# A change to a kernel

A Trainium2 kernel in Tile. Each change is traced through the code before it is run; then its result is given, and at the end why.

## The reference

~~~python
import jax, jax.numpy as jnp
from jax import lax
import numpy as np
D_MODEL = 1024
BATCH = 1
SEQ = 512
DEPTH = 2
CHUNK = 64
N_EVEN = (DEPTH + 1) // 2
N_ODD = DEPTH // 2
EPS = 1e-6
POOL_WINDOWS = (2, 4, 8, 16)
POOL_GROUP = D_MODEL // 8
POOL_WIDTH = POOL_GROUP * len(POOL_WINDOWS)
SC_WIDTH = D_MODEL // 2
SC_GROUPS = 8
CONV_WIDTH = 3
AB_IN = POOL_WIDTH + 3 * SC_WIDTH
AB_OUT = POOL_WIDTH + SC_WIDTH
GLA_HEADS = 4
GLA_DK = D_MODEL // 2
GLA_DV = D_MODEL
GLA_HK = GLA_DK // GLA_HEADS
GLA_HV = GLA_DV // GLA_HEADS
GLA_RANK = 16
GLA_TAU = 16.0
GLA_IN = 2 * GLA_DK + 2 * GLA_DV + GLA_RANK
D_FF = 2816
kernel_name = "hybrid_pool_shortconv_gla_convffn"
def rmsnorm(x, g):
    xf = x.astype(jnp.float32)
    y = xf * lax.rsqrt(jnp.mean(xf * xf, axis=-1, keepdims=True) + EPS)
    return (y * g.astype(jnp.float32)).astype(x.dtype)
def causal_dwconv(u, w, b):
    k = w.shape[0]
    s = u.shape[1]
    up = jnp.pad(u, ((0, 0), (k - 1, 0), (0, 0)))
    y = b
    for i in range(k):
        y = y + up[:, i:i + s] * w[i]
    return y
def pool_mixer(u, w, b, scale):
    bsz, s, _ = u.shape
    t = jnp.arange(1, s + 1, dtype=jnp.float32)[None, :, None]
    uf = u.astype(jnp.float32)
    outs = []
    for gi, win in enumerate(POOL_WINDOWS):
        ug = uf[..., gi * POOL_GROUP:(gi + 1) * POOL_GROUP]
        c = jnp.cumsum(ug, axis=1)
        c_lag = jnp.pad(c, ((0, 0), (win, 0), (0, 0)))[:, :s]
        mean = (c - c_lag) / jnp.minimum(t, float(win))
        outs.append(mean - ug)
    p = jnp.stack(outs, axis=2).astype(u.dtype)
    y = jnp.einsum('bsgc,gcd->bsgd', p, w).reshape(bsz, s, POOL_WIDTH) + b
    return y * scale
def gla_mixer(h, w_g2, b_g, norm_g):
    bsz, s, _ = h.shape
    f32 = jnp.float32
    q, k, v, r, gl = jnp.split(h, [GLA_DK, 2 * GLA_DK, 2 * GLA_DK + GLA_DV, 2 * GLA_DK + 2 * GLA_DV], axis=-1)
    g = jax.nn.log_sigmoid((gl @ w_g2 + b_g).astype(f32)) / GLA_TAU
    n = s // CHUNK
    def heads(t, hd):
        return t.astype(f32).reshape(bsz, n, CHUNK, GLA_HEADS, hd).transpose(0, 3, 1, 2, 4)
    q = heads(q, GLA_HK) * (GLA_HK ** -0.5)
    k = heads(k, GLA_HK)
    v = heads(v, GLA_HV)
    bcum = jnp.cumsum(heads(g, GLA_HK), axis=3)
    b_last = bcum[:, :, :, -1:]
    q_in = q * jnp.exp(bcum)
    k_in = k * jnp.exp(-bcum)
    mask = jnp.tril(jnp.ones((CHUNK, CHUNK), dtype=bool))
    att = jnp.where(mask, jnp.einsum('bhnlk,bhnmk->bhnlm', q_in, k_in), 0.0)
    o_intra = jnp.einsum('bhnlm,bhnmv->bhnlv', att, v)
    kv = jnp.einsum('bhnlk,bhnlv->bhnkv', k * jnp.exp(b_last - bcum), v)
    decay = jnp.exp(b_last[:, :, :, 0])
    def step(state, inp):
        kv_n, d_n = inp
        return d_n[..., None] * state + kv_n, state
    init = jnp.zeros((bsz, GLA_HEADS, GLA_HK, GLA_HV), f32)
    _, states = lax.scan(step, init, (jnp.moveaxis(kv, 2, 0), jnp.moveaxis(decay, 2, 0)))
    states = jnp.moveaxis(states, 0, 2)
    o = o_intra + jnp.einsum('bhnlk,bhnkv->bhnlv', q_in, states)
    o = o.transpose(0, 2, 3, 1, 4).reshape(bsz, s, GLA_HEADS, GLA_HV)
    o = o * lax.rsqrt(jnp.mean(o * o, axis=-1, keepdims=True) + EPS) * norm_g.astype(f32)
    o = o.reshape(bsz, s, GLA_DV) * jax.nn.silu(r.astype(f32))
    return o.astype(h.dtype)
def conv_ffn(h, w_up, conv_w, conv_b, w_down):
    u, v = jnp.split(h @ w_up, 2, axis=-1)
    u = causal_dwconv(u, conv_w, conv_b)
    return (jax.nn.gelu(u, approximate=False) * v) @ w_down
def setup_inputs(seed: int = 0) -> dict:
    key = jax.random.key(seed)
    ks = jax.random.split(key, 24)
    nrm = jax.random.normal
    f = jnp.float32
    return {
        "x": nrm(ks[0], (BATCH, SEQ, D_MODEL), f),
        "mix_norm": 1.0 + 0.02 * nrm(ks[1], (DEPTH, D_MODEL), f),
        "ffn_norm": 1.0 + 0.02 * nrm(ks[2], (DEPTH, D_MODEL), f),
        "ab_w_in": nrm(ks[3], (N_EVEN, D_MODEL, AB_IN), f) * D_MODEL ** -0.5,
        "pool_w": nrm(ks[4], (N_EVEN, len(POOL_WINDOWS), POOL_GROUP, POOL_GROUP), f) * POOL_GROUP ** -0.5,
        "pool_b": 0.02 * nrm(ks[5], (N_EVEN, POOL_WIDTH), f),
        "pool_scale": 1.0 + 0.02 * nrm(ks[6], (N_EVEN, POOL_WIDTH), f),
        "sc_conv_w": nrm(ks[7], (N_EVEN, CONV_WIDTH, SC_WIDTH), f) * CONV_WIDTH ** -0.5,
        "sc_conv_b": 0.02 * nrm(ks[8], (N_EVEN, SC_WIDTH), f),
        "ab_w_out": nrm(ks[9], (N_EVEN, AB_OUT, D_MODEL), f) * AB_OUT ** -0.5,
        "gla_w_in": nrm(ks[10], (N_ODD, D_MODEL, GLA_IN), f) * D_MODEL ** -0.5,
        "gla_w_g2": nrm(ks[11], (N_ODD, GLA_RANK, GLA_DK), f) * GLA_RANK ** -0.5,
        "gla_b_g": 0.1 * nrm(ks[12], (N_ODD, GLA_DK), f),
        "gla_norm": 1.0 + 0.02 * nrm(ks[13], (N_ODD, GLA_HV), f),
        "gla_w_out": nrm(ks[14], (N_ODD, GLA_DV, D_MODEL), f) * GLA_DV ** -0.5,
        "ffn_w_up": nrm(ks[15], (DEPTH, D_MODEL, 2 * D_FF), f) * D_MODEL ** -0.5,
        "ffn_conv_w": nrm(ks[16], (DEPTH, CONV_WIDTH, D_FF), f) * CONV_WIDTH ** -0.5,
        "ffn_conv_b": 0.02 * nrm(ks[17], (DEPTH, D_FF), f),
        "ffn_w_down": nrm(ks[18], (DEPTH, D_FF, D_MODEL), f) * D_FF ** -0.5,
        "final_norm": 1.0 + 0.02 * nrm(ks[19], (D_MODEL,), f),
    }
def reference(x, mix_norm, ffn_norm, ab_w_in, pool_w, pool_b, pool_scale, sc_conv_w, sc_conv_b,
              ab_w_out, gla_w_in, gla_w_g2, gla_b_g, gla_norm, gla_w_out, ffn_w_up, ffn_conv_w,
              ffn_conv_b, ffn_w_down, final_norm):
    for l in range(DEPTH):
        hn = rmsnorm(x, mix_norm[l])
        i = l // 2
        if l % 2 == 0:
            h = hn @ ab_w_in[i]
            pu, sb, sc, sx = jnp.split(h, [POOL_WIDTH, POOL_WIDTH + SC_WIDTH, POOL_WIDTH + 2 * SC_WIDTH], axis=-1)
            ya = pool_mixer(pu, pool_w[i], pool_b[i], pool_scale[i])
            yb = sb * causal_dwconv(sc * sx, sc_conv_w[i], sc_conv_b[i])
            y = jnp.concatenate([ya, yb], axis=-1) @ ab_w_out[i]
        else:
            y = gla_mixer(hn @ gla_w_in[i], gla_w_g2[i], gla_b_g[i], gla_norm[i]) @ gla_w_out[i]
        x = x + y
        x = x + conv_ffn(rmsnorm(x, ffn_norm[l]), ffn_w_up[l], ffn_conv_w[l], ffn_conv_b[l], ffn_w_down[l])
    return rmsnorm(x, final_norm)
_drawn_inputs = setup_inputs
def setup_inputs(seed=0):
    import zlib
    import numpy as np
    out = dict(_drawn_inputs(seed))
    spreads = {}
    factors = {'ffn_norm': 2.883,
     'pool_b': 3.753,
     'pool_scale': 4.369,
     'sc_conv_b': 4.108,
     'gla_b_g': 3.266,
     'gla_norm': 6.956,
     'ffn_conv_b': 4.32,
     'final_norm': 2.848}
    for name, (base, spread) in spreads.items():
        noise = np.random.default_rng([zlib.crc32(name.encode()), seed]).standard_normal(out[name].shape)
        drawn = base * np.exp(spread * noise) if base else spread * noise
        out[name] = __import__('jax').numpy.asarray(drawn.astype(out[name].dtype))
    for name, factor in factors.items():
        out[name] = (out[name] * factor).astype(out[name].dtype)
    return out
~~~

## The kernel

This version passes the check below. Parts that the changes do not touch are left out, as marked.

~~~python
from contextlib import ExitStack
import concourse.bass as bass
import concourse.tile as tile
from concourse import mybir
from concourse._compat import with_exitstack
F32 = mybir.dt.float32
F32R = mybir.dt.float32r
I32 = mybir.dt.int32
RSQRT_BITS = float(0x5F3759DF)
AF = mybir.ActivationFunctionType
ALU = mybir.AluOpType
P = 128
T = 512
D = 1024
KD = D // P
# ... lines 16 to 18 left out
CHUNK = 64
NCH = T // CHUNK
NTT = T // P
HEADS = 4
EPS = 1e-6
# ... lines 24 to 28 left out
WBLK = 1024
WPITCH = WBLK + 64
SKEW = 19
# ... lines 32 to 35 left out
H = T // 2
HK = KD // 2
QUARTER = HK * P
TILE_ORDER = (0, 4, 1, 5, 2, 6, 3, 7)
UNIT = 1.364
MM = 0.2272
PAIR = 7 * UNIT
PLAIN = 8 * UNIT
NORM = 0.46
PE_AT = {"p1": 0, "p2": 1, "p6": 3, "p5": 5, "p7": 6, "p4": 9, "p3": 11}
LEFT = {
    "p1": ("a1", 0), "p2": ("a1", 1), "p6": ("s2", 0), "p5": ("s31p", 1), "p7": ("s31p", 0), "p4": ("a2", 1),
    "p3": ("a2", 0),
}
DOWN_SEVEN = ("p1", "p2", "p6", "p5", "p7", "p3", "p4")
PE_AT_FIRST = {"p1": 0, "p2": 1, "p3": 2, "p6": 3, "p5": 4, "p7": 7, "p4": 9}
PE_AT_LAST = {"p1": 0, "p2": 1, "p6": 3, "p5": 5, "p7": 6, "p3": 7, "p4": 8}
HD = HK + 2
NPLAIN = NF - 2 * HD
DOWN_K = (5, 5)
DOWN_AT = (0, 5)
EXTRA = 2 * P
DOWN_UNIT = UNIT * HD / HK
EXTRA_AT = {"a1": (0, 0), "s31p": (0, 2), "s2": (1, 0), "a2": (1, 1)}
DOWN_LEFT = [NPLAIN + i for i in range(HK)] + [NF - 4, NF - 3]
DOWN_RIGHT = [NPLAIN + HK + i for i in range(HK)] + [NF - 2, NF - 1]
NDOWN = 4
VLOW = (1.6, 1.6, 1.6, 1.6)
ROWS = (1.6, 0.6, 3.6)
SILU = 5.6
ROOT = 2.2
L31 = (-1.4, -1.4)
# ... lines 68 to 73 stand in the diff
_n = 0
for _name, _w in (
    ("mix0", 8), ("mix1", 8), ("ffn0", 8), ("ffn1", 8), ("fin", 8),
    ("pool_b", 4), ("pool_scale", 4), ("sc_w", 12), ("sc_b", 4),
    ("b_g", 4), ("gnorm", 2),
    ("fw0", 66), ("fw1", 66), ("fb0", 22), ("fb1", 22),
):
    COLS[_name] = _n
    _n += _w
NCOLS = _n
@with_exitstack
def trunk_kernel(ctx, tc, xT, cols, w_first, w_lead, w_ab, w_pool, w_abo, w_vg, w_qk, w_r, w_g2, w_go, w_up, w_dn, w_ds, w_de, out):
    nc = tc.nc
    V, S, G, PE = nc.vector, nc.scalar, nc.gpsimd, nc.tensor
    cp = ctx.enter_context(tc.tile_pool(name="cp", bufs=1))
    big = ctx.enter_context(tc.tile_pool(name="big", bufs=NBIG))
    wp = ctx.enter_context(tc.tile_pool(name="wp", bufs=3))
    wsp = ctx.enter_context(tc.tile_pool(name="wsp", bufs=4))
    hp = ctx.enter_context(tc.tile_pool(name="hp", bufs=2))
    sp = ctx.enter_context(tc.tile_pool(name="sp", bufs=2))
    ps = ctx.enter_context(tc.tile_pool(name="ps", bufs=8, space=bass.MemoryType.PSUM))
    def slot(dt=F32, name="s"):
        return big.tile([P, T], dt, tag="s", name=name)
    stage = {}
    def open_stage(name, bufs=NSIDE):
        if "stack" in stage:
            stage["stack"].close()
        stage["stack"] = ctx.enter_context(ExitStack())
        stage[name] = stage["stack"].enter_context(tc.tile_pool(name=name, bufs=bufs))
    def side(dt=F32, name="s"):
        return stage["side"].tile([P, T], dt, tag="s", name=name)
    open_stage("side")
    def half(name):
        return hp.tile([P, H], F32, tag="h", name=name)
    def bank(name="ps"):
        return ps.tile([P, T], F32, tag="ps", name=name)
    xall = cp.tile([P, KD * T], F32, tag="x", name="xall")
    x3 = xall.rearrange("p (k t) -> p k t", k=KD)
# ... lines 112 to 115 left out
    def col(name, i=0):
        c = COLS[name] + i
        return colt[:, c : c + 1]
    gains = cp.tile([P, KD], F32, tag="gains", name="gains")
    lead = []
    def lead_load(k0, k1):
        raw = wp.tile([P, WBLK], F32, tag="raw", name="raw_lead")[:, : (k1 - k0) * T]
        src = w_lead[k0 - 1 : k1 - 1].rearrange("k p n -> p k n")
# ... lines 124 to 127 left out
    first = wp.tile([P, WBLK], F32, tag="raw", name="raw_lead")[:, : T + KD]
# ... lines 129 to 146 left out
    ones = cp.tile([P, P], F32, tag="ones", name="ones")
# ... lines 148 to 150 left out
    warm_in = sp.tile([P, 1], F32, tag="warm", name="warm_in", bufs=1)
    S.activation(warm_in, ones[:, 0:1], AF.Abs_reciprocal_sqrt)
    warm = ps.tile([P, T], F32, tag="ps", name="warm")
# ... lines 154 to 157 left out
    eps_t = cp.tile([P, 1], F32, tag="eps", name="eps_t")
# ... lines 159 to 161 left out
    ident = cp.tile([P, P], F32, tag="ident", name="ident")
# ... lines 163 to 167 left out
    def f32(ap):
        return ap.bitcast(F32)
# ... lines 170 to 173 left out
        yield from ((j, k0, kt) for k0, kt in zip(DOWN_AT, DOWN_K) for j in range(4))
        yield from ((j, k0, kt) for j in range(4, KD) for k0, kt in zip(DOWN_AT, DOWN_K))
# ... lines 176 to 193 left out
    order = weight_order()
    ready = []
    loads = []
    fetched = [0]
    def fetch_steps():
# ... lines 199 to 202 left out
        raw = wp.tile([P, WBLK], F32, tag="raw", name="raw")[:, :m]
        loads.append(nc.sync.dma_start(raw, src).ins)
        parts = []
        def high():
            parts.append(wsp.tile([P, WPITCH], F32R, tag="hi", name="hi")[:, h0 : h0 + m])
            S.activation(parts[0], raw, AF.Copy)
        def low():
            parts.append(wsp.tile([P, WPITCH], F32R, tag="lo", name="lo")[:, h0 : h0 + m])
            V.tensor_tensor(parts[1], raw, f32(parts[0]), ALU.subtract)
            ready.append([t.rearrange("p (k n) -> p k n", k=kt) for t in parts])
        return high, low
    def fetch():
        high, low = fetch_steps()
        high()
        low()
    def ensure(n):
        while fetched[0] < n:
            fetch()
    def weights():
        while len(ready) <= AHEAD and fetched[0] < NBLOCKS:
            fetch()
        return ready.pop(0)
    pending = []
    done = [0]
    def after(n, fn):
        pending.append((done[0] + n, fn))
# ... lines 229 to 231 left out
        for p in due:
            pending.remove(p)
        for p in due:
            p[1]()
    def accumulate(out, wh, wl, ah, al, first=True, last=True, step=None, cut=0, loose=False, each=None):
        n = len(ah)
        if cut:
            accumulate(out, wh, wl, ah[:cut], al[:cut], first, False)
            accumulate(out, wh[:, cut:, :], wl[:, cut:, :], ah[cut:], al[cut:], False, last)
            return
# ... lines 242 to 248 stand in the diff
                    each()
            if step:
                step()
    def project(rhs_h, rhs_l, fl, advance=True, cut=0):
        h, l = weights()
        o = bank(fl)
        accumulate(o, h, l, rhs_h, rhs_l, cut=cut)
        if advance:
            tick()
        return o
    def pre_split(k, gname):
        done = S.activation(xh[k], x[k], AF.Copy, scale=col(gname, k))
        V.scalar_tensor_tensor(xl[k], x[k], col(gname, k), f32(xh[k]), ALU.mult, ALU.subtract)
        return done.ins
    def square_acc(k, acc, ts=slice(0, T), queued=False):
        if k == 0 and ts.start == 0:
            S.activation(acc[:, ts], x[0][:, ts], AF.Square)
            return
        sq = slot(name="sq")
        S.activation(sq[:, ts], x[k][:, ts], AF.Square)
        if queued:
            G.dma_start(acc, sq, accum_op=ALU.add)
        else:
            V.tensor_tensor(acc[:, ts], acc[:, ts], sq[:, ts], ALU.add)
    def rsqrt_small(dst, ssum, n, width, between=None):
        v = sp.tile([P, n], F32, tag=f"v{n}", name="v")
        V.tensor_scalar(v, ssum, 1.0 / width, EPS, ALU.mult, ALU.add)
        y = sp.tile([P, n], F32, tag=f"y{n}", name="y")
        S.activation(y, ssum, AF.Abs_reciprocal_sqrt, bias=eps_t, scale=1.0 / width)
# ... lines 278 to 283 left out
    def norm_wide(acc, width, name="rs"):
        ah, al = slot(F32R, "nh"), slot(F32R, "nl")
        y, t, rs = slot(name="ny"), slot(name="nt"), slot(name=name)
        b = []
        def totals():
            b.append(bank("ss"))
            PE.matmul(b[0], ones_r, ah, start=True, stop=False)
            PE.matmul(b[0], ones_r, al, start=False, stop=True)
# ... lines 292 to 301 left out
    def spread_small(y, n):
        b = bank("bc")[:, : n * P]
        for c in range(n):
            PE.matmul(
                b[:, c * P : (c + 1) * P], y[:, c : c + 1].broadcast_to([P, P]), ident, start=True, stop=True
            )
        return b
    def sums(acc, c0=0, n=NTT):
# ... lines 310 to 313 left out
    def norm_rows(acc, first, second):
        y4 = sp.tile([P, NTT], F32, tag="y4", name="y4")
        rs = slot(name="rs")
# ... lines 317 to 320 left out
        acc = []
# ... lines 322 to 333 left out
    def scaled(o, rs, tag):
# ... lines 335 to 337 left out
    lo_t, hi_t = slice(0, H), slice(H, T)
    k1, k2 = range(HK), range(HK, KD)
    def mix_parts(i, gname, minus_gain):
        m = {}
        def scale():
# ... lines 343 to 350 left out
        def sums():
# ... lines 352 to 358 left out
        def high():
            m["h"] = {}
            for n in (1, 0):
                m["h"][n] = slot(F32R, "th")
                S.activation(m["h"][n], m["t"][n], AF.Copy)
        def low():
            parts = {}
            for n in (1, 0):
                lo = slot(F32R, "tl")
                V.tensor_tensor(lo, m["t"][n], f32(m["h"][n]), ALU.subtract)
                parts[n] = m["h"][n], lo
            return parts
# ... lines 371 to 382 left out
    def at(t, fn):
        events.append((t, len(events), fn))
# ... lines 385 to 396 left out
        for ins in nc.cur_bb.bb.instructions:
            if ins.engine in planned:
                tail[ins.engine] = ins
    def block(t_load, t_high, t_low):
        steps = []
        at(t_load, lambda: steps.extend(fetch_steps()))
        at(t_high, lambda: steps[0]())
        at(t_low, lambda: steps[1]())
    def seven_weights(src, base, pool, sums, behind=False, lead=None, later=0.0, begin=(26.0, 20.0, 15.4, 9.7), early=0.0, low31=None):
        w = {}
        def load_sum():
            s31 = w["s31"] = stage[pool].tile([P, WBLK], F32, tag="sum", name="s31", bufs=sums)
            part = src[:, None, D : D + QUARTER].broadcast_to([P, 2, QUARTER])
# ... lines 410 to 414 left out
            w["raw", 0] = wp.tile([P, WBLK], F32, tag="raw", name="raw")
            nc.sync.dma_start(w["raw", 0], src[:, :D])
        def load_right():
            w["raw", 1] = wp.tile([P, WBLK], F32, tag="raw", name="raw")
# ... lines 419 to 424 left out
        def high(name, src, wide=True):
            h = tiles("hi", wide)
            S.activation(h, src(), AF.Copy)
            w[name] = (h, src)
        def low(name, wide=True):
            h, src = w[name]
            lo = tiles("lo", wide)
            V.tensor_tensor(lo, src(), f32(h), ALU.subtract)
            w[name] = (h, lo)
# ... lines 434 to 440 left out
            V.tensor_tensor(s2, w["raw", 0][:, QUARTER:], s2, ALU.subtract)
# ... lines 442 to 464 left out
        for n, (t, step) in enumerate(zip(when, steps)):
# ... lines 466 to 469 left out
        blocks = src.rearrange("p (a n) -> p a n", a=4)
        def load():
            raw = e["raw"] = wp.tile([P, WBLK], F32, tag="raw", name="raw_e")
            if queued:
                nc.sync.dma_start(raw[:, : 2 * EXTRA], src[:, : 2 * EXTRA])
                e["s31"] = raw[:, 2 * EXTRA :].rearrange("p (a n) -> p a n", a=2)
                nc.sync.dma_start(e["s31"], blocks[:, 2:3, :].broadcast_to([P, 2, EXTRA]))
            else:
                nc.sync.dma_start(raw[:, : 3 * EXTRA], src[:, : 3 * EXTRA])
# ... lines 479 to 493 left out
        def part(kind, i, lo, hi):
            if (kind, i) not in e:
                e[kind, i] = wsp.tile([P, WPITCH], F32R, tag=kind, name=f"{kind}_e")[:, SKEW : SKEW + WBLK]
            return e[kind, i][:, lo:hi], e["xe" if i else "raw"][:, lo:hi]
        def high(*args):
            h, raw = part("hi", *args)
            S.activation(h, raw, AF.Copy)
        def low(*args):
            h = part("hi", *args)[0]
            low, raw = part("lo", *args)
            V.tensor_tensor(low, raw, f32(h), ALU.subtract)
        whole, sums_31, left, right = (0, 0, 2 * EXTRA), (0, 2 * EXTRA, WBLK), (1, 0, EXTRA), (1, EXTRA, 3 * EXTRA)
        for t, step in zip(ET if queued else (-10.6, *ET[1:]), (
            load, queued_sum, load_right, lambda: high(*whole), lambda: low(*whole), first_sums, sums,
            lambda: high(*left), lambda: low(*left), lambda: high(*sums_31), lambda: low(*sums_31),
            lambda: high(*right), lambda: low(*right),
        )):
            at(base + t, step)
        return e
    def seven_product(w, b, ops, name, out, first, ts, only=None, low_last=False, extra=None):
        if out not in b:
            b[out] = bank("st" + out)
        piece, side = LEFT[name]
        ks = [slice(side * QUARTER + k * P, side * QUARTER + (k + 1) * P) for k in range(HK)]
        h, lo = [[t[:, c] for c in ks] for t in w[piece]]
        if extra:
            i, c = EXTRA_AT[piece]
            ks = [slice((c + side) * EXTRA + k * P, (c + side) * EXTRA + (k + 1) * P) for k in range(HD - HK)]
            h, lo = [x0 + [extra[e, i][:, c] for c in ks] for x0, e in ((h, "hi"), (lo, "lo"))]
        ah, al = ops[name]()
        for i in range(3) if only is None else (only,):
            wt, a = ((h, ah), (lo, ah), (h, al))[i] if low_last else ((h, ah), (h, al), (lo, ah))[i]
            for k in range(len(a)):
                PE.matmul(
                    b[out][:, ts], wt[k], a[k],
                    start=first and i == 0 and k == 0, stop=i == 2 and k == len(a) - 1,
                    skip_group_check=True,
                )
# ... lines 532 to 535 left out
    def mix_out(name, gname, acc, lead, fetched):
# ... lines 537 to 541 left out
        def part(n, ks, first, last):
            if first:
                o[n] = (bank(name), *ready.pop(0))
            out, h, lo = o[n]
            accumulate(out, h[:, ks, :], lo[:, ks, :], y_h[ks], y_l[ks], first, last, loose=True)
        for ks, first in ((slice(0, 6), True), (slice(6, KD), False)):
# ... lines 548 to 558 left out
        parts = [mix_parts(i, gname, minus) for i in range(HK)]
        sq = {}
        def outputs(n, j, e):
            def low():
                V.scalar_tensor_tensor(xl[j], x[j], col(gname, j), f32(xh[j]), ALU.mult, ALU.subtract)
            def square():
                sq[n] = acc if n == 0 else slot(name="sq")
                S.activation(sq[n], x[j], AF.Square)
                if 0 < n < KD - 1 and n != 2:
                    G.dma_start(acc if n % 2 else sq[2], sq[n], accum_op=ALU.add)
# ... lines 569 to 578 left out
            else:
                _, _, sums, high, split_low = parts[j - HK]
# ... lines 581 to 592 left out
    def ffn(l, acc, mixed, finish, ahead, halves_last=False):
        rs, norm = norm_wide(acc, D)
# ... lines 595 to 608 left out
        def seven(j, base):
            b, q = {}, {}
            w = seven_weights(w_up[l, j], base, "up", 3, j <= 3, j if j < 6 else None, 0.8 if j in (6, 7) else 0.0)
            def product(*args):
                if not rhs:
                    rhs.update(operands(mixed))
                seven_product(w, b, rhs, *args)
            def keep(dst):
                S.activation(dst, b["x"][:, :H], AF.Copy)
# ... lines 618 to 631 left out
            ):
                apart = j in (0, NF - 1)
                if apart and name == "p3":
                    out, first = "w", True
                when = PE_AT_FIRST if j == 0 else PE_AT_LAST if j == NF - 1 else PE_AT
                t = base + when[name] * UNIT + (NORM if j == 0 and when[name] > 4 else 0.0)
                for i in range(3) if j == 0 and name in ("p2", "p3") else (None,):
                    wait = 1.5 * UNIT if (name, i) == ("p2", 2) else (i or 0) * UNIT / 3
                    at(t + wait, lambda a=(name, out, first, ts, i, j == 0 and name in ("p2", "p3")): product(*a))
            late = UNIT + NORM if j == 0 else 0.0
# ... lines 642 to 645 left out
            after = base + PAIR + (NORM + 1.6 if j == 0 else NORM + 0.5 if j == 1 else 0.0)
# ... lines 647 to 655 left out
        def split_m():
            j = len(mh)
            pool = stage["dn"] if j < NDOWN // 2 else big
            mh.append(pool.tile([P, T], F32R, tag="s", name="mh"))
            ml.append(pool.tile([P, T], F32R, tag="s", name="ml"))
            split(mh[j], ml[j], ms[j])
        mixed_m = {}
        def mix_m(i, t):
# ... lines 664 to 674 left out
            def sums():
# ... lines 676 to 685 left out
            def tb_part():
                h, lo = (xh[HK + i], xl[HK + i]) if i < HK else (slot(F32R, "eh"), slot(F32R, "el"))
                split(h, lo, ms[DOWN_RIGHT[i]])
                mixed_m["p6", i] = h[:, hi_t], lo[:, hi_t]
                mixed_m["p4", i] = h[:, lo_t], lo[:, lo_t]
            at(t, low_part)
            at(t + 0.4, right_part)
            at(t + 1.1, sums)
            at(t + 3.4, ta_part)
            at(t + 4.0, tb_part)
        for t, part in zip((5.9, 6.3, 7.99 * UNIT, 11.5, 12.0, 12.7, 13.4, 14.1), norm):
            at(t, part)
        def gelu_table():
            ready_in = sp.tile([P, 1], F32, tag="warm", name="warm", bufs=1)
# ... lines 700 to 702 left out
        base = 5 * UNIT
# ... lines 704 to 707 left out
        at(base + 5.6, lambda: open_stage("dn", NDOWN))
        for t in (5.8, 6.6, 8.0, 10.3, 10.9, 14.5, 15.2, 16.4, 17.6, 18.3):
            at(base + t, split_m)
        for i in range(HD):
            mix_m(i, base + MIXT[i])
        o, late, ops = {}, {}, {}
        def down(j, k0, kt):
            h, lo = ready.pop(0)
            first = j not in o
            if j not in o:
# ... lines 718 to 725 stand in the diff
                o["half"] = bank("dn")
            accumulate(
                o["half"][:, :H], h, lo,
# ... lines 729 to 739 stand in the diff
                b["yz"] = o.get(2 * p)
                out, first, ts = {
                    "p1": ("x", True, lo_t), "p2": ("yz", False, lo_t), "p6": ("x", False, lo_t),
# ... lines 743 to 755 stand in the diff
            at(base + 3 * DOWN_UNIT + 0.1, lambda: keep("kk", hi_t))
            at(base + 4 * DOWN_UNIT + 0.2, lambda: add_p5("kk"))
            at(base + 5 * DOWN_UNIT + 0.1, lambda: keep("uu", hi_t))
            at(base + 5 * DOWN_UNIT + 0.6, lambda: add_p5("uu"))
            at(base + 7 * DOWN_UNIT + 0.1, lambda: keep("uu", lo_t))
            return q
        def add_x(j, out, ts=slice(0, T), queued=False):
            V.tensor_tensor(out, out, rs[:, ts], ALU.mult)
            if queued:
                G.dma_start(x[j], out, accum_op=ALU.add)
            else:
                V.tensor_tensor(x[j][:, ts], out, x[j][:, ts], ALU.add)
        def free_left(p):
            kk = parts[p]["kk"]
            V.tensor_tensor(kk, o[2 * p], kk, ALU.add)
        def add_right(p, queued=False):
# ... lines 772 to 782 stand in the diff
        def plain_down(j, n=None):
            nonlocal t
            while blocks and n != 0 and (blocks[0][0] == j or (j == 0 and blocks[0][0] < 4)):
                jj, k0, kt = blocks.pop(0)
# ... lines 787 to 798 stand in the diff
            t += 7 * DOWN_UNIT
        def done_left(p, then):
            at(t - 1.8, lambda: free_left(p))
            at(then + (2.3 if p < HK - 1 else -1.1), lambda: add_x(2 * p, parts[p]["kk"], queued=False))
            at(then + (4.0 if p < HK - 1 else 0.9), lambda: finish(2 * p))
        def done_right(p, t):
            queued = False
            at(t, lambda: add_right(p, queued))
            at(t + (8.6 if queued else 3.3 if p < HK - 1 else 2.4), lambda: finish(2 * p + 1))
# ... lines 808 to 835 stand in the diff
        run_plan()
    acc = slot(name="acc")
    pus = [bank("pu") for g in range(4)]
    parts = {}
    def lead_split(n):
        raw, k0, k1 = lead[n]
        hi = wsp.tile([P, WPITCH], F32R, tag="hi", name="hi_lead")[:, : (k1 - k0) * T]
        lo = wsp.tile([P, WPITCH], F32R, tag="lo", name="lo_lead")[:, : (k1 - k0) * T]
        if n < 2:
            for c in (slice(0, 2 * P), slice(2 * P, T)):
                V.tensor_copy(hi[:, c], raw[:, c])
            for c in (slice(0, 2 * P), slice(2 * P, T)):
                V.tensor_tensor(lo[:, c], raw[:, c], f32(hi[:, c]), ALU.subtract)
        else:
            split(hi, lo, raw)
        for k in range(k0, k1):
            parts[k] = [t[:, (k - k0) * T : (k - k0 + 1) * T] for t in (hi, lo)]
    def lead_x(k):
        S.activation(xh[k], x[k], AF.Copy, scale=gains[:, k : k + 1])
        V.scalar_tensor_tensor(xl[k], x[k], gains[:, k : k + 1], f32(xh[k]), ALU.mult, ALU.subtract)
    def lead_products(k):
        for i, (w, a) in enumerate(((0, xh), (0, xl), (1, xh)) if k == 2 else ((0, xh), (1, xh), (0, xl))):
            for g in range(4):
                PE.matmul(
                    pus[g], parts[k][w][:, g * P : (g + 1) * P], a[k],
                    start=k == 0 and i == 0, stop=k == KD - 1 and i == 2,
                )
    with tc.manual_schedule(engines=set(planned)):
        V.tensor_copy(gains, first[:, :KD])
# ... lines 865 to 887 left out
        rs, norm = norm_wide(acc, D)
        for step in norm[:2]:
# ... lines 890 to 925 left out
    pw_raw = wp.tile([P, WBLK], F32, tag="raw", name="raw_pw")[:, : 4 * P]
# ... lines 927 to 944 left out
    acc = slot(name="acc")
# ... lines 946 to 955 left out
    acc = total[0]
# ... lines 957 to 984 left out
    rs = slot(name="rs")
# ... lines 986 to 1011 left out
        S.activation(e, e, AF.Exp, scale=-1.0)
    def log_gate2(h):
        e = heads[h]["e"]
        S.activation(e, e, AF.Ln, bias=1.0)
# ... lines 1016 to 1035 left out
        S.activation(bc, bc, AF.Exp, scale=1.0 / 16.0)
        S.activation(ek, ek, AF.Exp, scale=1.0 / 16.0)
# ... lines 1038 to 1066 left out
    wide = [P, NTT, CHUNK]
# ... lines 1068 to 1109 left out
        high, low = heads[h]["att"]
# ... lines 1111 to 1116 left out
        high, low = [t[:, : T - P] for t in heads[h]["kt"]]
# ... lines 1118 to 1126 left out
        kt = q.pop("kt")
# ... lines 1128 to 1146 left out
    def out_norm(h, t, root=2.2):
# ... lines 1148 to 1187 left out
        def high():
            y_h[i] = slot(F32R, "yh")
            S.activation(y_h[i], sil[i], AF.Copy)
        def low():
            y_l[i] = slot(F32R, "yl")
            V.tensor_tensor(y_l[i], sil[i], f32(y_h[i]), ALU.subtract)
# ... lines 1194 to 1196 left out
    def mix_in_plan(i, t, last=4.2):
        scale, _, sums, high, low = mix_parts(i, "mix1", minus_gain)
# ... lines 1199 to 1217 left out
    first = True
    for b, (n, ks) in enumerate(zip(VG_COLS, VG_K)):
        k0 = 0
        for i, kt in enumerate(ks):
# ... lines 1222 to 1247 left out
    def pair(src, kind, h, between=None, early=0.0, begin=(26.0, 20.0, 15.4, 9.7), calm=None, low31=None):
# ... lines 1249 to 1252 left out
        left, right = ("q", "k") if kind == "qk" else ("r", "n")
        def product(name):
            if not pair_ops:
                pair_ops.update(operands(mixed))
            out, first, ts = {
                "p1": ("x", True, lo_t), "p2": ("yz", True, lo_t), "p6": ("x", False, lo_t),
                "p5": ("z", True, lo_t), "p7": ("x", False, lo_t), "p3": ("yz", False, hi_t),
                "p4": ("x", False, lo_t),
            }[name]
            seven_product(w, b, pair_ops, name, out, first, ts)
        def keep(tile, ts):
            if tile not in q:
                q[tile] = slot(name=tile)
            S.activation(q[tile][:, ts], b["x"][:, lo_t], AF.Copy)
        def add_p5(tile):
            V.tensor_tensor(q[tile][:, hi_t], b["z"][:, lo_t], q[tile][:, hi_t], ALU.add)
# ... lines 1269 to 1297 left out
        else:
            late = 1.5 if h == 2 else 0.15
# ... lines 1300 to 1317 left out
    def head_out(h, root=2.2):
# ... lines 1319 to 1354 left out
    pair(w_r, "r", 2, early=3.4)
    head_gates(1, 4.5, 1.5)
    pair(w_r, "r", 3, {1: (lambda: head_rows(2),), 5: (lambda: head_rows(3),)}, 1.2, (20.0, 14.5, 13.0, 9.0), 1)
    head_gates(2, -5.0, 1.5)
    head_gates(3, 3.0, 1.5)
    for i in range(2):
        block(t - 9.5 + 2.5 * i, t - 6.0 + 3.5 * i, t - 4.8 + 4.0 * i)
    run_plan()
    acc = slot(name="acc")
    open_stage("up")
# ... lines 1365 to 1443 stand in the diff
            V.tensor_scalar(res[1], to[c][1], y2[:, c : c + 1], None, ALU.mult)
# ... lines 1445 to 1456 stand in the diff
    k = w.shape[0] // P
    b = w.shape[1] // n
    return w.reshape(k, P, b, n).transpose(2, 1, 0, 3).reshape(b, P, k * n)
def kernel(**inputs):
    import numpy as np
    import concourse.bacc as _bacc
    from concourse.bass_utils import run_bass_kernel_spmd as _run
    a = {k: np.asarray(v) for k, v in inputs.items()}
    def chunks(v):
        return v.reshape(-1, P).T
    cols = np.concatenate(
# ... lines 1468 to 1471 left out
        axis=1,
    )
    gw = a["gla_w_in"][0]
    vg = np.concatenate([gw[:, 1024:1280], gw[:, 3072:3088], gw[:, 1280:2048]], axis=1).reshape(KD, P, VG)
    parts, c0 = [], 0
    for n, ks in zip(VG_COLS, VG_K):
        k0 = 0
        for kt in ks:
            parts.append(vg[k0 : k0 + kt, :, c0 : c0 + n].transpose(1, 0, 2).reshape(P, kt * n))
            k0 += kt
        c0 += n
    g2 = np.zeros((STACK, T), a["gla_w_g2"].dtype)
# ... lines 1484 to 1489 left out
    host = {
# ... lines 1491 to 1493 left out
        "w_lead": a["ab_w_in"][0][P:, : 4 * P].reshape(KD - 1, P, 4 * P),
        "w_ab": _blocks(a["ab_w_in"][0][:, 4 * P :], P),
        "w_pool": a["pool_w"][0].transpose(1, 0, 2).reshape(P, 4 * P),
        "w_abo": _blocks(a["ab_w_out"][0], P),
        "w_vg": np.concatenate(parts, axis=1),
        "w_qk": np.concatenate([_blocks(gw[:, :512], P), _blocks(gw[:, 512:1024], P)], axis=2),
        "w_r": _blocks(gw[:, 2048:3072], P).reshape(HEADS, 2, P, D).transpose(0, 2, 1, 3).reshape(HEADS, P, 2 * D),
        "w_g2": g2,
        "w_go": _blocks(a["gla_w_out"][0], P),
        "w_up": np.stack(up),
        "w_dn": np.stack([_blocks(a["ffn_w_down"][l][: NPLAIN * P], P) for l in range(2)]),
        "w_ds": np.stack([
            _blocks(a["ffn_w_down"][l][NPLAIN * P : NPLAIN * P + D], P).reshape(HK, 2, P, D).transpose(0, 2, 1, 3).reshape(HK, P, 2 * D)
            for l in range(2)
        ]),
        "w_de": np.stack([
            _blocks(a["ffn_w_down"][l][NPLAIN * P + D :], P).reshape(HK, 2, P, 4 * P).transpose(0, 2, 1, 3).reshape(HK, P, 8 * P)
# ... lines 1511 to 1513 left out
    nc = _bacc.Bacc("TRN2", target_bir_lowering=False, num_devices=1, dynamic_dma_scratch_size=2048)
    arrays, args = {}, []
    for name, v in host.items():
        v = np.ascontiguousarray(v)
        arrays[f"in_{name}"] = v
        args.append(nc.dram_tensor(f"in_{name}", v.shape, mybir.dt.from_np(v.dtype), kind="ExternalInput").ap())
    for i, (shape, dtype) in enumerate(_OUTS):
        dt = mybir.dt.from_np(np.dtype(dtype))
        args.append(nc.dram_tensor(f"out_{i}", shape, dt, kind="ExternalOutput").ap())
    with tile.TileContext(nc) as tc:
# ... lines 1524 to 1528 stand in the diff
~~~

## The check

Each version is built for the chip and then run in the instruction-level simulator with its race detector on. The run must end, and the outputs must be finite and agree with the reference within bounds. A version can fail by a data race, a semaphore race, a deadlock, NaN or inf, wrong values, a read of memory that it has not written, or a refusal by the build. The simulator fills memory that was never written with NaN and refuses most reads of bytes that still belong to an earlier tile. Tile gives a tile its slot at its first write; tiles of one tag take their slots in the order in which the code first writes them, while other ready work may be reordered; a deadlock over slots is found when the kernel is built.

## Change 1, to the kernel above

~~~diff
--- before.py
+++ after.py
@@ -68,6 +68,12 @@
 KEYS = 1.6
 GATE = 3.0
 MIXL = 5.8
+HALF_AT = ((12.1, 5.2, 4.0), (13.0, 5.2, 4.0))
+LEFT_AT = 4.5
+RIGHT_AT = 0.3
+EARLY = (0, 2, 4)
+SPREAD = 5
+TURNED = 3
 MIXT = (19.6, 25.3, 31.0, 36.7, 42.4, 48.1)
 ET = (-16.0, -11.5, -9.0, -3.2, -1.7, 0.0, 0.7, 2.2, 2.25, 2.4, 4.4, 5.3, 7.6)
 COLS = {}
@@ -242,7 +248,8 @@
         for i, (w, a) in enumerate(((wh, ah), (wh, al), (wl, ah))):
             for k in range(n):
                 PE.matmul(
-                    out, w[:, k, :], a[k], start=first and i == 0 and k == 0, stop=last and i == 2 and k == n - 1,
+                    out, w[k] if isinstance(w, list) else w[:, k, :], a[k],
+                    start=first and i == 0 and k == 0, stop=last and i == 2 and k == n - 1,
                     skip_group_check=loose,
                 )
                 if each:
@@ -718,8 +725,6 @@
                 o[j] = bank("dn")
             accumulate(o[j], h, lo, mh[k0 : k0 + kt], ml[k0 : k0 + kt], first, k0 + kt == NPLAIN, loose=True)
         def down_half(half, k0, kt):
-            if half == 0:
-                late[k0] = ready.pop(0)
             h, lo = late[k0]
             ts = slice(half * H, half * H + H)
             if k0 == 0:
@@ -729,11 +734,11 @@
                 [m[:, ts] for m in mh[k0 : k0 + kt]], [m[:, ts] for m in ml[k0 : k0 + kt]],
                 k0 == 0, k0 + kt == NPLAIN, each=tick,
             )
-        def down_seven(p, base):
+        def down_seven(p, base, in_halves=False):
             w = seven_weights(w_ds[l, p], base, "dn", 2, begin=(23.5, 15.5, 11.0, 6.2))
             extra = extra_weights(w_de[l, p], base, p == 0)
             b, q = {}, {}
-            def product(name):
+            def product(name, only=None):
                 if not ops:
                     for n in LEFT:
                         ops[n] = lambda n=n: [[mixed_m[n, i][e] for i in range(HD)] for e in range(2)]
@@ -743,13 +748,15 @@
                     "p5": ("z", True, lo_t), "p7": ("x", False, lo_t), "p3": ("yz", False, hi_t),
                     "p4": ("x", False, lo_t),
                 }[name]
-                seven_product(w, b, ops, name, out, first, ts, extra=extra)
+                seven_product(w, b, ops, name, out, first, ts, only, extra=extra)
             def keep(tile, ts):
                 if tile not in q:
                     q[tile] = slot(name=tile)
                 S.activation(q[tile][:, ts], b["x"][:, lo_t], AF.Copy)
             def add_p5(tile):
                 V.tensor_tensor(q[tile][:, hi_t], b["z"][:, lo_t], q[tile][:, hi_t], ALU.add)
+            if in_halves:
+                return q, b, product, keep, add_p5
             for n, name in enumerate(DOWN_SEVEN):
                 at(base + n * DOWN_UNIT, lambda name=name: product(name))
             at(base + 1 * DOWN_UNIT + 0.1, lambda: keep("kk", lo_t))
@@ -772,11 +779,85 @@
             uu = parts[p]["uu"]
             V.tensor_tensor(uu, o[2 * p + 1], uu, ALU.subtract)
             add_x(2 * p + 1, uu, queued=queued)
-        def early_right(p):
-            j = 2 * p + 1
-            q = parts[p]
-            V.tensor_tensor(q["uu"], q["uu"], rs, ALU.mult)
-            V.tensor_tensor(x[j], x[j], q["uu"], ALU.subtract)
+        def last_pair(p, base):
+            left, right = 2 * p, 2 * p + 1
+            q, b, product, keep, add_p5 = down_seven(p, base, True)
+            now = base
+            def step(us, fn):
+                nonlocal now
+                at(now, fn)
+                now += us
+            def half_block(n, half):
+                k0, kt = DOWN_AT[n], DOWN_K[n]
+                if half == 0:
+                    for d, fn in zip(HALF_AT[n], kept_block(n)):
+                        at(now - d, fn)
+                step(1.5 * kt * MM, lambda: down_half(half, k0, kt))
+            rest = []
+            def kept_block(n):
+                parts, side = [], P * (DOWN_K[0] - 2)
+                def load():
+                    src, kt, wide, _ = next(order)
+                    fetched[0] += 1
+                    parts.append(wp.tile([P, WBLK], F32, tag="raw", name="raw")[:, : kt * wide])
+                    loads.append(nc.sync.dma_start(parts[0], src).ins)
+                def high():
+                    if not rest:
+                        rest.append(slot(F32R, "rest"))
+                    parts.append(stage["dn"].tile([P, WBLK], F32R, tag="sum", name="kept", bufs=2))
+                    S.activation(parts[1][:, : 5 * P], parts[0], AF.Copy)
+                def low():
+                    raw, h = parts
+                    more = rest[0][:, 2 * n * P : 2 * n * P + 2 * P]
+                    V.tensor_tensor(h[:, 5 * P :], raw[:, :side], f32(h[:, :side]), ALU.subtract)
+                    V.tensor_tensor(more, raw[:, side:], f32(h[:, side : 5 * P]), ALU.subtract)
+                    blocks = h.rearrange("p (k n) -> p k n", n=P), more.rearrange("p (k n) -> p k n", n=P)
+                    late[DOWN_AT[n]] = blocks[0][:, :5, :], [blocks[0][:, 5 + k, :] if k < 3 else blocks[1][:, k - 3, :] for k in range(5)]
+                return load, high, low
+            def left_half(ts):
+                kk = q["kk"][:, ts]
+                V.tensor_tensor(kk, o[left][:, ts], kk, ALU.add)
+                add_x(left, kk, ts)
+            def right_low():
+                uu = q["uu"][:, lo_t]
+                V.tensor_tensor(uu, b["x"][:, lo_t], rs[:, lo_t], ALU.mult)
+                V.tensor_tensor(x[right][:, lo_t], x[right][:, lo_t], uu, ALU.subtract)
+            def right_high():
+                uu = q["uu"][:, hi_t]
+                V.tensor_tensor(uu, uu, rs[:, hi_t], ALU.mult)
+                V.tensor_tensor(x[right][:, hi_t], x[right][:, hi_t], uu, ALU.subtract)
+            step(DOWN_UNIT, lambda: product("p1"))
+            at(now + 0.1, lambda: keep("kk", lo_t))
+            step(DOWN_UNIT, lambda: product("p2"))
+            at(now + LEFT_AT, lambda: left_half(lo_t))
+            at(now + LEFT_AT + 1.6, lambda: finish("left", lo_t))
+            step(DOWN_UNIT, lambda: product("p6"))
+            at(now + 0.1, lambda: keep("kk", hi_t))
+            half_block(0, 0)
+            step(DOWN_UNIT, lambda: product("p7"))
+            at(now + 0.1, lambda: keep("uu", hi_t))
+            at(now + 0.3, lambda: finish("table"))
+            half_block(1, 0)
+            at(now + 0.1, lambda: add_x(right, o["half"][:, :H], lo_t))
+            step(DOWN_UNIT, lambda: product("p4"))
+            at(now + 0.1, right_low)
+            at(now + 1.0, lambda: finish("right"))
+            step(DOWN_UNIT, lambda: product("p5"))
+            at(now + 0.1, lambda: add_p5("kk"))
+            at(now + 0.1, lambda: add_p5("uu"))
+            at(now + 0.4, right_high)
+            step(DOWN_UNIT / 3, lambda: product("p3", 0))
+            step(0.9, lambda: finish("sums"))
+            for i in (1, 2):
+                step(DOWN_UNIT / 3, lambda i=i: product("p3", i))
+            at(now + 0.1, lambda: left_half(hi_t))
+            at(now + 0.9, lambda: finish("left", hi_t))
+            at(now - 0.01, lambda: after(SPREAD, lambda: finish("spread")))
+            half_block(0, 1)
+            at(now + 0.1, lambda: finish("scale", EARLY))
+            half_block(1, 1)
+            at(now + 0.4, lambda: add_x(right, o["half"][:, :H], hi_t))
+            at(now + 0.5, lambda: finish("end"))
         t = base + 9 * UNIT
         blocks = list(down_blocks())
         parts = {}
@@ -787,12 +868,8 @@
                 n = n and n - 1
                 first = t < base + 9.5 * UNIT
                 block(t - (16.0 if jj < 6 else 13.0), t - (9.3 if first else 8.0 if jj == 5 else 6.0 if jj < 5 else 5.2), t - (7.0 if first else 6.5 if jj == 5 else 4.5 if jj < 5 else 4.0))
-                if halves_last and jj == KD - 1:
-                    at(t, lambda a=(0, k0, kt): down_half(*a))
-                    t += 1.5 * kt * MM
-                else:
-                    at(t, lambda a=(jj, k0, kt): down(*a))
-                    t += 3 * kt * MM
+                at(t, lambda a=(jj, k0, kt): down(*a))
+                t += 3 * kt * MM
         def sevens(p):
             nonlocal t
             parts[p] = down_seven(p, t)
@@ -808,28 +885,21 @@
         plain_down(0)
         plain_down(4)
         plain_down(5)
-        order = ((6, 0), (6, 1), (6, 1), (7, 2))
-        for p, (j, n) in enumerate(order):
+        down_order = ((6, 0), (6, 1), (6, 1), (7, 2))
+        for p, (j, n) in enumerate(down_order):
+            if halves_last and p == HK - 1:
+                last_pair(p, t)
+                break
             sevens(p)
             gap = 1.5 * n * NPLAIN * MM if p < HK - 1 else 0.0
             done_left(p, t + gap)
             if p < HK - 1:
                 done_right(p, t + gap + 4.9)
-            elif halves_last:
-                at(t + 0.5, lambda: early_right(p))
             else:
                 for i in range(KD - 2):
                     at(t - 2.6 + 1.25 * i, lambda i=i: pre_split(i, "mix1"))
             plain_down(j, n)
-        if halves_last:
-            at(t, lambda: add_x(KD - 1, o["half"][:, :H], lo_t))
-            at(t, lambda: finish(KD - 1, 0))
-            for k0, kt in zip(DOWN_AT, DOWN_K):
-                at(t, lambda a=(1, k0, kt): down_half(*a))
-                t += 1.5 * kt * MM
-            at(t, lambda: add_x(KD - 1, o["half"][:, :H], hi_t))
-            at(t, lambda: finish(KD - 1, 1))
-        else:
+        if not halves_last:
             done_right(HK - 1, t + 0.3)
         for i in range(ahead):
             block(t - 8.0 + 2 * i, t - 6.0 + 2.5 * i, t - 4.5 + 2.5 * i)
@@ -1365,79 +1435,61 @@
     ready_in = sp.tile([P, 1], F32, tag="warm", name="warm", bufs=1)
     tc.keep_in_program_order(S.activation(ready_in, ones[:, 0:1], AF.Abs_reciprocal_sqrt))
     mixed = mix_out("go", "ffn1", acc, 2, 2)
-    squares = []
+    squares, half_squares = [], {}
     first_out = out[0]
     second_out = out[1].rearrange("(t a) b -> t (a b)", a=KD // 2)
-    tokens, factors = [], []
-    def last(j, half=None):
-        if not squares:
-            squares.append(slot(name="acc"))
-        acc = squares[0]
-        if half is None:
-            square_acc(j, acc)
-            S.activation(x[j], x[j], AF.Copy, scale=col("fin", j))
-            if j == KD - 2:
-                table = sp.tile([P, 1], F32, tag="warm", name="warm", bufs=1)
-                S.activation(table, ones[:, 0:1], AF.Abs_reciprocal_sqrt)
-            return
-        ts = slice(half * 256, half * 256 + 256)
-        sq = slot(name="sq")[:, :256]
-        S.activation(sq, x[j][:, ts], AF.Square)
-        y2 = sp.tile([P, 2], F32, tag="y2", name="y2")
-        b = []
-        def part(i, t):
-            if not b:
-                b.append(bank("ss"))
+    lo_t, hi_t = slice(0, T // 2), slice(T // 2, T)
+    scaled = {}
+    def totals(pieces):
+        b = bank("ss")
+        for i, t in enumerate(pieces):
             for c in range(2):
                 PE.matmul(
-                    b[0][:, c : c + 1], t[:, c * P : (c + 1) * P], ones[:, 0:1],
-                    start=i == 0 and c == 0, stop=i == 1, skip_group_check=True,
+                    b[:, c : c + 1], t[:, c * P : (c + 1) * P], ones[:, 0:1],
+                    start=i == 0 and c == 0, stop=i == len(pieces) - 1, skip_group_check=True,
                 )
-        def root():
-            y = sp.tile([P, 2], F32, tag="v2", name="y")
-            t = sp.tile([P, 2], F32, tag="t2", name="t")
-            S.activation(y, b[0][:, :2], AF.Abs_reciprocal_sqrt, bias=eps_t, scale=1.0 / D)
-            V.scalar_tensor_tensor(t, b[0][:, :2], D * EPS, y, ALU.add, ALU.mult)
-            V.scalar_tensor_tensor(t, t, -0.5 / D, y, ALU.mult, ALU.mult)
-            V.scalar_tensor_tensor(y2, t, 1.5, y, ALU.add, ALU.mult)
-        if half == 0:
-            S.activation(x[j][:, ts], x[j][:, ts], AF.Copy, scale=col("fin", j))
-            def both():
-                part(0, acc[:, ts])
-                part(1, sq)
-                root()
-            def spread():
-                tokens.append(spread_small(y2, 2))
-                factors.append(y2)
-                scale_first((0,))
-            after(14, both)
-            after(23, spread)
-            return
-        xf = slot(name="xf")[:, :256]
-        V.tensor_scalar(xf, x[j][:, ts], col("fin", j), None, ALU.mult)
-        scale_first((2, 4))
+        return b
+    def root(b):
+        y2 = sp.tile([P, 2], F32, tag="y2", name="y2")
+        y = sp.tile([P, 2], F32, tag="v2", name="y")
+        t = sp.tile([P, 2], F32, tag="t2", name="t")
+        S.activation(y, b[:, :2], AF.Abs_reciprocal_sqrt, bias=eps_t, scale=1.0 / D)
+        V.scalar_tensor_tensor(t, b[:, :2], D * EPS, y, ALU.add, ALU.mult)
+        V.scalar_tensor_tensor(t, t, -0.5 / D, y, ALU.mult, ALU.mult)
+        V.scalar_tensor_tensor(y2, t, 1.5, y, ALU.add, ALU.mult)
+        return y2
+    def square(j, ts):
+        if j not in half_squares:
+            half_squares[j] = slot(name="sq")
+        sq = half_squares[j][:, ts]
+        S.activation(sq, x[j][:, ts], AF.Square)
+        return sq
+    def gained(j, ts):
+        S.activation(x[j][:, ts], x[j][:, ts], AF.Copy, scale=col("fin", j))
+    def scale_first(ks):
+        b = scaled["tokens"]
+        for k in ks:
+            o3 = x3[:, k : k + 2, lo_t]
+            V.tensor_tensor(o3, o3, b[:, None, : T // 2].broadcast_to([P, 2, T // 2]), ALU.mult)
+            nc.sync.dma_start(first_out[k * P : (k + 2) * P, :].rearrange("(a p) t -> p a t", p=P), o3)
+    def last_half():
+        j = KD - 1
+        sq = square(j, hi_t)
+        xf = slot(name="xf")[:, : T // 2]
+        V.tensor_scalar(xf, x[j][:, hi_t], col("fin", j), None, ALU.mult)
+        scale_first(tuple(k for k in range(0, KD, 2) if k not in EARLY))
         to = [[bank("to") for e in range(2)] for c in range(2)]
         def turn(k):
             for c in range(2):
-                at = ts.start + c * P
+                at = hi_t.start + c * P
                 src = xf[:, c * P : (c + 1) * P] if k == j else x[k][:, at : at + P]
                 PE.transpose(to[c][k // 4][:, k % 4 * P : k % 4 * P + P], src, ident)
-        for k in range(5):
+        for k in range(TURNED):
             turn(k)
-        part(0, acc[:, ts])
-        part(1, sq)
-        first_rows = bank("tf")
-        for c in range(2):
-            for k in range(KD - 2, KD):
-                PE.transpose(first_rows[:, (2 * c + k - KD + 2) * P :][:, :P], x[k][:, c * P : (c + 1) * P], ident)
-        for k in range(5, KD):
+        sums = totals((squares[0][:, hi_t], half_squares[KD - 2][:, hi_t], sq))
+        for k in range(TURNED, KD):
             turn(k)
-        root()
-        first = slot(name="first")
-        for c in range(2):
-            cs = slice(2 * c * P, 2 * c * P + 2 * P)
-            S.activation(first[:, cs], first_rows[:, cs], AF.Copy, scale=factors[0][:, c : c + 1])
-        nc.sync.dma_start(first_out[D - 2 * P :, :].rearrange("(c p) n -> p c n", c=2), first.rearrange("p (c n) -> p c n", c=2))
+        y2 = root(sums)
         for c in range(2):
             res = [slot(name="res") for e in range(2)]
             S.activation(res[0], to[c][0], AF.Copy, scale=y2[:, c : c + 1])
@@ -1445,12 +1497,32 @@
             for e in range(2):
                 queue = nc.scalar if c and not e else nc.sync
                 queue.dma_start(second_out[c * P : (c + 1) * P, e * T : (e + 1) * T], res[e])
-    def scale_first(ks):
-        ts, b = slice(0, 256), tokens[0]
-        for k in ks:
-            o3 = x3[:, k : k + 2, ts]
-            V.tensor_tensor(o3, o3, b[:, None, :256].broadcast_to([P, 2, 256]), ALU.mult)
-            nc.sync.dma_start(first_out[k * P : (k + 2) * P, :].rearrange("(a p) t -> p a t", p=P), o3)
+    def last(what, arg=None):
+        if not squares:
+            squares.append(slot(name="acc"))
+        acc = squares[0]
+        if what == "table":
+            table = sp.tile([P, 1], F32, tag="warm", name="warm", bufs=1)
+            S.activation(table, ones[:, 0:1], AF.Abs_reciprocal_sqrt)
+        elif what == "left":
+            sq = square(KD - 2, arg)
+            if arg == lo_t:
+                V.tensor_tensor(acc[:, arg], acc[:, arg], sq, ALU.add)
+            gained(KD - 2, arg)
+        elif what == "right":
+            square(KD - 1, lo_t)
+            gained(KD - 1, lo_t)
+        elif what == "sums":
+            scaled["y2"] = root(totals((acc[:, lo_t], half_squares[KD - 1][:, lo_t])))
+        elif what == "spread":
+            scaled["tokens"] = spread_small(scaled["y2"], 2)
+        elif what == "scale":
+            scale_first(arg)
+        elif what == "end":
+            last_half()
+        else:
+            square_acc(what, acc)
+            S.activation(x[what], x[what], AF.Copy, scale=col("fin", what))
     ffn(1, acc, mixed, last, 0, True)
 _OUTS = [((2, D, T // 2), "float32")]
 def _blocks(w, n):
@@ -1524,5 +1596,4 @@
         trunk_kernel(tc, *args)
     r = _run(nc, [arrays], core_ids=[0])
     o = r.results[0]["out_0"]
-    first = np.concatenate([o[0][: D - 2 * P].T, o[0][D - 2 * P :]], axis=1)
-    return np.concatenate([first, o[1].reshape(T // 2, D)])[None]
+    return np.concatenate([o[0].T, o[1].reshape(T // 2, D)])[None]
~~~

### Trace

1. The hunks in order.
- Constants: `HALF_AT`, `LEFT_AT`, `EARLY`, `SPREAD`, `TURNED` are added; `RIGHT_AT` has no printed reader.
- `accumulate`: a weight operand may be a Python list of blocks.
- `down_half`: the `ready.pop(0)` goes; `late[k0]` must be filled elsewhere.
- `down_seven`: gains `in_halves`, returning early with `q, b, product, keep, add_p5`; `product` passes `only`.
- `early_right` is replaced by `last_pair` with `kept_block`. It uses tag "raw" (3 slots), tag "sum" of pool "dn" (2 slots), one `big` slot "rest", and banks `o["half"]`, `x`, `z`, `o[6]`.
- `plain_down` and the tail lose their half cases; the local `order` becomes `down_order`.
- `last` is rewritten as named phases with `totals`, `root`, `square`, `gained`, `scale_first`, `last_half`.
- Host: the first half is always `o[0].T`.

2. Does `next(order)` reach the generator, and in the right position? `ffn` no longer binds `order` in the printed lines, so the closure reaches `order = weight_order()`. The loop runs `plain_down` for 0 to 3, 4 and 5, then (6,0), (6,1), (6,1), and breaks at p=3. That leaves exactly the two blocks of j=7. DOWN_UNIT is 1.364*6/4 = 2.046. Block (6,5,5) starts at t6 and loads at t6-13.0. Since base = t6+3.408, the first kept load at base+6.138-12.1 = base-5.96 is t6-2.55. The second is at base+9.888-13.0 = base-3.11. The generator is therefore drawn in order, and `ready` is popped only for blocks that were appended to it.

3. Kept layout. Each block is kt=5 by 128 = 640 columns. `h[:, :5*P]` holds the highs. `side` = 3*128 = 384, so `h[:, 640:1024]` holds three lows, filling WBLK exactly. `more` takes columns 0:256 for n=0 and 256:512 for n=1 of a 512-column slot. The list picks blocks 5, 6, 7 of `h` and then 0, 1 of `more`, so k = 0..4 each meet their own low. In `accumulate`, `wl` is a list and `wh` an AP; `cut` is 0, so no list is sliced in two dimensions. The tiles are F32R like the moving operand.

4. Is `late` written before use? For n=0 the high is at base+0.94, the low at base+2.14 and the use at base+6.14. For n=1 they are at 4.69, 5.89 and 9.89. Half 1 reuses the same entries, and both kept tiles fit two "sum" slots. The second needs the slot of p=3's `s31`, so the S copy at base+4.69 waits for that tile's last V read. That time is in omitted lines 442 to 469. The original schedule has p5, which consumes `s31p`, at base+6.14, so its split is due before then. The printed lines show no cycle, but this slot stays a risk.

5. The order is now p1, p2, p6, half, p7, half, p4, p5, p3. Does p4, reading `a2`, now wait on a slot held until p5? Tag "hi" has 4 slots. At p4 the live tiles are `s31p`, extra 0 (holding the `a1` and `s31p` extras), extra 1 (`s2` and `a2` extras) and `a2`. That makes four. `a1` ends at p2, earlier on PE, leaving its slot for a later tile. The kept blocks are not in `wsp`, so the count of four is not exceeded. The "lo" tag counts the same. The `tiles` helper is left out, but four live tiles in four slots leaves no forced wait on p5.

6. Algebra of the x bank. `x` collects p1 (kept as kk low), p6 (kk high), p7 (uu high), p4. p5 goes to `z` and p3 to `o[6]`, so moving p4 before p5 alters neither. `right_low` multiplies `b["x"]` by `rs` directly (one PSUM input) and subtracts from x; `add_x(right, o["half"])` adds the plain part. Formerly uu was kept, multiplied and subtracted: the same value. `q["uu"]` is created by `keep("uu", hi_t)` near base+9.99, before `right_low` at 13.74. `right_high` follows `add_p5("uu")`. `left_half(lo_t)` at 8.59 follows p2; the high half follows the third p3 piece.

7. p3 in three pieces: `only` = 0, 1, 2, with `first` False, so no start clears `o[6]`. The reader between p2 and p3 touches the low columns; the dependency tracking orders same-bank accesses of two engines. The Trainium skill's PSUM page says two engines in one bank and quadrant at once are an error, which that ordering excludes.

8. Norm sums. `finish(0)` writes `acc` whole with Square; 1 to 5 add. The latest, `finish(5)`, is at base+8.2, before the left low at 10.19. "left" low adds x6. "sums" at about 16.37 takes `acc` low and x7's low square, written by "right" at 14.64 after x7's low half is final. That is eight chunks. In `last_half`, `acc` high plus the high halves of `half_squares[6]` and the new square make eight again. In `totals` only the first matmul starts. Column 1's first matmul finds its bit clear and overwrites, as the PSUM page of the Trainium skill describes for two groups on disjoint columns.

9. Spread timing. `after(5, ...)` is registered 0.01 before `down_half(1, 0)`, which ticks once for each of 15 matmuls. So `scaled["tokens"]` exists before `finish("scale", EARLY)`. `scale_first` covers k = 0, 2, 4, then 6, whose low halves were gained earlier. All 1024 rows of `out[0]` are written, matching `o[0].T`. The high half uses `x[k]` gained, and `xf` for k=7, before the transposes.

10. Does `scaled = {}` hide the earlier `def scaled(o, rs, tag)` from anything still to run? The printed part of `ffn` does not call it; omitted lines do not show. `lo_t` and `hi_t` are rebound to equal slices, so `arg == lo_t` holds.

11. PSUM: live in the tail are at most `x`, `z`, `o[6]`, `half`, `ss`, `bc`, then four `to` banks with `x`, `z` and `o[6]` done. That gives 4 `to` + `ss` + `bc` + `half` = 7 of 8.

12. `big` slots: "rest" is one extra live slot, first written by V at base+2.14 just before V's `add_x` for p=2's kk at 2.3. If no slot were free there and only V's later work could free one, V would wait on itself. NBIG is omitted. The old code's end held different tiles ("first", separate squares), so tightness cannot be formed.

13. Weighing: values, output coverage and name binding all close. The riskiest new accesses are the kept tiles, in "sum" and in the extra `big` slot; `late[DOWN_AT[n]] = ...` ahead of each `down_half` closes their data side. Slot deadlock stays possible but is shown by no printed line. The forecast is a pass.

Verdict before the run: it passes the check (chance of passing: 66 in 100).

### Result

The version passed the check.

## Why change 1 passed

A near version produced NaN or inf:

~~~text
output 0 (1, 512, 1024): relative error nan (under 2e-2 is asked for); farthest at (0, 0, 0): nan for -3.9942026138305664; 524288 of 524288 elements are not finite
~~~

From that version to this one (the hunks that bear on the fault; 5 others are left out):

~~~diff
--- before.py
+++ after.py
@@ -71,4 +71,6 @@
 HALF_AT = ((12.1, 5.2, 4.0), (13.0, 5.2, 4.0))
 LEFT_AT = 4.5
+RIGHT_AT = 0.3
+EARLY = (0, 2, 4)
 SPREAD = 5
 TURNED = 3
@@ -815,4 +837,26 @@
             step(DOWN_UNIT, lambda: product("p7"))
             at(now + 0.1, lambda: keep("uu", hi_t))
+            at(now + 0.3, lambda: finish("table"))
+            half_block(1, 0)
+            at(now + 0.1, lambda: add_x(right, o["half"][:, :H], lo_t))
+            step(DOWN_UNIT, lambda: product("p4"))
+            at(now + 0.1, right_low)
+            at(now + 1.0, lambda: finish("right"))
+            step(DOWN_UNIT, lambda: product("p5"))
+            at(now + 0.1, lambda: add_p5("kk"))
+            at(now + 0.1, lambda: add_p5("uu"))
+            at(now + 0.4, right_high)
+            step(DOWN_UNIT / 3, lambda: product("p3", 0))
+            step(0.9, lambda: finish("sums"))
+            for i in (1, 2):
+                step(DOWN_UNIT / 3, lambda i=i: product("p3", i))
+            at(now + 0.1, lambda: left_half(hi_t))
+            at(now + 0.9, lambda: finish("left", hi_t))
+            at(now - 0.01, lambda: after(SPREAD, lambda: finish("spread")))
+            half_block(0, 1)
+            at(now + 0.1, lambda: finish("scale", EARLY))
+            half_block(1, 1)
+            at(now + 0.4, lambda: add_x(right, o["half"][:, :H], hi_t))
+            at(now + 0.5, lambda: finish("end"))
         t = base + 9 * UNIT
         blocks = list(down_blocks())
@@ -1434,5 +1478,5 @@
         xf = slot(name="xf")[:, : T // 2]
         V.tensor_scalar(xf, x[j][:, hi_t], col("fin", j), None, ALU.mult)
-        scale_first((KD - 2,))
+        scale_first(tuple(k for k in range(0, KD, 2) if k not in EARLY))
         to = [[bank("to") for e in range(2)] for c in range(2)]
         def turn(k):
~~~

The change replaces the tail with phases driven only by events planned in `last_pair`, so it breaks most easily if a phase is never scheduled. Nothing else writes the output.

Two lines keep it right. `at(now + 0.1, lambda: finish("scale", EARLY))` stores chunks 0 to 5 of the first token half. `at(now + 0.5, lambda: finish("end"))` runs `last_half`. There `scale_first(tuple(k for k in range(0, KD, 2) if k not in EARLY))` adds k = 6, and the `second_out` stores follow. Since `EARLY = (0, 2, 4)`, the two calls together cover all 1024 rows.

The near version's `last_pair` ended after `at(now + 0.1, lambda: keep("uu", hi_t))`. It had no `finish("sums")`, `"spread"`, `"scale"` or `"end"`, and no p4, p5 or p3. Neither `scale_first` nor `last_half` was reached, so no DMA wrote `out`.

The check's text says that memory never written holds NaN. The message agrees: 524288 of 524288 elements are not finite, which is 512 × 1024. A merely missing product would likely have given wrong finite values.

Here the sums arrive in order too: `finish("right")` at base+14.64 precedes `finish("sums")` at base+16.37.

On a chip. No chip run of this version is shown, and a pass in the simulator leaves that open.

The trace in hindsight. The forecast was right. Steps 8 and 9 decided it: eight squares reach each total, and the `scale` and `end` phases cover every first-half row. Step 9 does not spell out the `second_out` stores, which `last_half` makes for both c and both e.

The recount agrees: DOWN_UNIT 2.046, kept loads at base-5.96 and base-3.11, the left low phase at base+10.19, fifteen matmuls per half block.

Steps 4, 5, 10 and 12 rested partly on left-out lines: the `tiles` helper, the "sum" readers, callers of the earlier `scaled`, and NBIG. The result settles those doubts for the build and the simulator: no slot deadlock and no name failure. It does not show how much slack the slots had.

To carry over. When a kernel's tail is split into named phases that planned events call, check that every phase is scheduled, and that the calls which store the output cover all its rows exactly as the host reads them.
